# A change to a kernel

A Trainium2 kernel in raw Bass. Each change is traced through the code before it is run; then its result is given, and at the end why.

## The inputs

From the reference program:

~~~python
D_MODEL = 2048
BATCH = 1
SEQ = 256
DEPTH = 1
N_HEADS = 8
HEAD_DIM = 128
ATTN_DIM = N_HEADS * HEAD_DIM
IDX_HEADS = 16
IDX_DIM = 64
TOPK_MAX = 256
Q_BLOCK = 128
NUM_BUCKETS = 32
MAX_DISTANCE = 128
CONV_CH = 1024
CONV_WIDTH = 31
D_FF = 5632
FFN_RES_WEIGHT = 0.5
EPS = 1e-6
IN_SPLITS = (ATTN_DIM,
             ATTN_DIM,
             ATTN_DIM,
             IDX_HEADS * IDX_DIM,
             IDX_DIM,
             IDX_HEADS,
             2 * CONV_CH,
             2 * D_MODEL)
IN_DIM = int(sum(IN_SPLITS))
IN_OFFSETS = tuple(int(o) for o in np.cumsum(IN_SPLITS)[:-1])
kernel_name = "hybrid_dsa_conformer_gated_macaron"
_drawn_inputs = setup_inputs
def setup_inputs(seed: int = 0) -> dict:
    key = jax.random.key(seed)
    ks = iter(jax.random.split(key, 32))
    f32 = jnp.float32
    def w(shape, fan_in):
        return jax.random.normal(next(ks), (DEPTH,) + shape, f32) * fan_in ** -0.5
    def gain(n):
        return 1.0 + 0.05 * jax.random.normal(next(ks), (DEPTH, n), f32)
    def small(n, s=0.02):
        return s * jax.random.normal(next(ks), (DEPTH, n), f32)
    x = jax.random.normal(next(ks), (BATCH, SEQ, D_MODEL), f32)
    rel_bias = 0.5 * jax.random.normal(next(ks), (NUM_BUCKETS, N_HEADS), f32)
    return {
        "x": x,
        "rel_bias": rel_bias,
        "ffn1_pre_g": gain(D_MODEL),
        "ffn1_wg": w((D_MODEL, D_FF), D_MODEL),
        "ffn1_wu": w((D_MODEL, D_FF), D_MODEL),
        "ffn1_wd": w((D_FF, D_MODEL), D_FF),
        "ffn1_post_g": gain(D_MODEL),
        "mix_pre_g": gain(D_MODEL),
        "w_in": w((D_MODEL, IN_DIM), D_MODEL),
        "b_gate": small(2 * D_MODEL, 0.1),
        "w_o": w((ATTN_DIM, D_MODEL), ATTN_DIM),
        "conv_dw": w((CONV_WIDTH, CONV_CH), CONV_WIDTH),
        "conv_dw_b": small(CONV_CH),
        "conv_ln_g": gain(CONV_CH),
        "conv_ln_b": small(CONV_CH),
        "w_pw2": w((CONV_CH, D_MODEL), CONV_CH),
        "w_out": w((D_MODEL, D_MODEL), D_MODEL),
        "mix_post_g": gain(D_MODEL),
        "ffn2_pre_g": gain(D_MODEL),
        "ffn2_wg": w((D_MODEL, D_FF), D_MODEL),
        "ffn2_wu": w((D_MODEL, D_FF), D_MODEL),
        "ffn2_wd": w((D_FF, D_MODEL), D_FF),
        "ffn2_post_g": gain(D_MODEL),
    }
def setup_inputs(seed=0):
    import zlib
    import numpy as np
    out = dict(_drawn_inputs(seed))
    spreads = {}
    factors = {'conv_ln_b': 4.273, 'ffn2_post_g': 3.581}
    for name, (base, spread) in spreads.items():
        noise = np.random.default_rng([zlib.crc32(name.encode()), seed]).standard_normal(out[name].shape)
        drawn = base * np.exp(spread * noise) if base else spread * noise
        out[name] = __import__('jax').numpy.asarray(drawn.astype(out[name].dtype))
    for name, factor in factors.items():
        out[name] = (out[name] * factor).astype(out[name].dtype)
    return out
~~~

## The kernel

This version passes the check below. Parts that the changes do not touch are left out, as marked.

~~~python
import numpy as np
import concourse.bass as bass
from concourse import mybir
from contextlib import ExitStack
P = 128
D = 2048
SEQ = 256
TT = SEQ // P
KT = D // P
FF = 5632
FT = FF // P
CW = 512
EPS = 1e-6
HEADS, HD = 8, 128
IH, IDIM = 16, 64
CONV = 1024
CT = CONV // P
TAPS = 31
PAD = TAPS - 1
TOPK = 64
BUCKETS = 32
RING = 4
SK = 2
BLK = D // CW
KB = CW // P
NH = 2 * BLK
# ... lines 27 to 31 left out
SPAN = 2 * P + P
RELS = 3 * P - 1
Q_AT, K_AT, V_AT, QI_AT = 0, 1024, 2048, 3072
KI_AT = 4096
GLU_AT = KI_AT + IDIM + IH
GATE_AT = GLU_AT + 2 * CONV
NSMALL = IDIM + IH
UP_CHUNKS = FF // CW
UP_SLABS = 2 * KT // SK
DOWN_SLABS = FT // SK
FFN_LEFT = [2, 2]
FFN_SLABS = UP_CHUNKS * UP_SLABS + BLK * DOWN_SLABS
def mix_chunks():
    plan = [("a0", 8, 0), ("gt0", 8, 1), ("kiwi", 4, None), ("a1", 8, 0), ("gt1", 8, 1)]
    plan += [(f"qk{i}", 8, i % 2) for i in range(6)]
# ... lines 47 to 54 stand in the diff
        table[name] = (at, slabs, buf, None if buf is None else freed[buf])
        at += slabs
        if buf is not None:
            freed[buf] += 1
    return table, at, freed
MIX, MIX_END, MIX_FREED = mix_chunks()
SEVEN = (1, 3, 5, 6)
SUMMED = UP_CHUNKS - 1
DOWN_SEVEN = (9, 11, 13, 15, 17, 19)
EXTRA = (5, 7)
SEVEN_OF = (DOWN_SEVEN, DOWN_SEVEN + EXTRA)
# ... lines 66 to 70 left out
CONVERT = {0: (0,), 1: (1,), 2: (2,), 3: (3, 4), 4: (5,), 5: (6,), 6: (7,), 7: (8,), 8: (9,), 10: (10,)}
SEVENS = len(SEVEN) * SUMMED + len(SEVEN_OF[0]) + len(SEVEN_OF[1])
# ... lines 73 to 80 stand in the diff
M1, M5, M6, M7 = range(4)
C11, C21, C12, C22 = range(4)
S5, S6, S3, S7 = range(4)
Z_SUM, P_SUM, R_SUM = range(3)
def build(nc, x, rel_bias, f1_wg, f1_wu, f1_wd, f1_post, w_in, b_gate, w_o, conv_dw,
# ... lines 86 to 90 left out
    with ctx:
        at = [nc.sbuf_base + (-nc.sbuf_base) % 64]
        WORD = 2048
        def sb(name, shape, dt=f32, over=None):
            size = 4 * int(np.prod(shape[1:]))
            size += -size % 32
            off = at[0] if over is None else over
            if over is None:
                at[0] += size
            return nc.alloc_sbuf_tensor_at(name, shape, dt, offset=off), off
        ident, _ = sb("ident", [P, P])
        mean_w, _ = sb("mean_w", [P, P])
        vec, _ = sb("vec", [P, 80])
        fsq, _ = sb("fsq", [P, TT, BLK])
        stat, _ = sb("stat", [P, 56])
        minus_half, _ = sb("minus_half", [P, 1])
        at[0] += -at[0] % WORD
        wsum, _ = sb("wsum", [P, 3, CW])
        wsum_hi, _ = sb("wsum_hi", [P, 3, CW], f32r)
        res, _ = sb("res", [P, TT, D])
        act_hi, o_act = sb("act_hi", [P, NH, TT, 2, P], f32r)
        act_lo, _ = sb("act_lo", [P, NH, TT, 2, P], f32r)
        fout, _ = sb("fout", [P, NH, TT, HW], over=o_act)
        raw, _ = sb("raw", [P, RING, SK * CW])
        whi, _ = sb("whi", [P, RING, SK * CW], f32r)
        wlo, _ = sb("wlo", [P, RING, SK * CW], f32r)
# ... lines 117 to 119 left out
        h_f, _ = sb("h_f", [P, FT, SEQ], over=o_hlo)
        gpost, o_gpost = sb("gpost", [P, D])
        at[0] += 4 * CW
        nat, o_nat = sb("nat", [P, TT, CW])
        sg, o_sg = sb("sg", [P, TT, CW])
        junk, _ = sb("junk", [P, D], over=o_nat)
        bgate, o_bgate = sb("bgate", [P, 2, CW])
        assert o_bgate == o_sg + 4 * TT * CW
        comb, _ = sb("comb", [P, 4, CW], over=o_sg)
        down_wsum_lo, _ = sb("down_wsum_lo", [P, 3, CW], f32r, over=o_nat - 4 * CW)
# ... lines 130 to 132 left out
        extra_full, _ = sb("extra_full", [P, len(EXTRA), SK, SEQ], over=o_ehi)
        extra_sum, _ = sb("extra_sum", [P, len(EXTRA), 4, P], over=o_elo)
        assert o_elo + 16 * P * len(EXTRA) <= o_dsum
        down_hi, _ = sb("down_hi", [P, len(DOWN_SEVEN), 4, P], f32r, over=o_dsum)
        square_out, _ = sb("square_out", [P, TT, CW], over=o_dsum)
        o_dlo = o_dsum + 16 * P * len(DOWN_SEVEN)
        down_lo, _ = sb("down_lo", [P, len(DOWN_SEVEN), 4, P], f32r, over=o_dlo)
        down_sum, _ = sb("down_sum", [P, len(DOWN_SEVEN), 4, P], over=o_dlo)
        assert o_dlo + 16 * P * len(DOWN_SEVEN) <= o_act + 8 * KT * SEQ
        small, _ = sb("small", [P, TT, NSMALL])
        dwt, _ = sb("dwt", [P, CT, TAPS])
        assert at[0] <= nc.sbuf_usable_end, at[0]
        x_t, _ = sb("x_t", [P, NH, TT, 2, P], over=h_end - 4 * KT * SEQ)
        at[0] = o_h
        asum_hi, _ = sb("asum_hi", [P, len(SEVEN), 4, P], f32r)
        asum_lo, o_asum_lo = sb("asum_lo", [P, len(SEVEN), 4, P], f32r)
        asum, _ = sb("asum", [P, len(SEVEN), 4, P], over=o_asum_lo)
        afull, _ = sb("afull", [P, TT, 2, P])
        wsum_lo, _ = sb("wsum_lo", [P, 3, CW], f32r)
        raw_deep, _ = sb("raw_deep", [P, DEEP - RING, SK * CW])
        assert at[0] <= o_hlo, at[0]
        at[0] = o_h
        conv_in, o_cin = sb("conv_in", [P, CT, PAD + SEQ])
# ... lines 156 to 172 stand in the diff
        conv_lo, _ = sb("conv_lo", [P, CT, SEQ], f32r, over=o_cout)
        attn_hi, _ = sb("attn_hi", [P, HEADS, SEQ], f32r, over=o_qi)
# ... lines 175 to 185 stand in the diff
        chan, _ = sb("chan", [P, 2, SEQ], over=o_pt + 4 * SEQ)
        ki_pad, _ = sb("ki_pad", [P, TT, 2, P], over=o_pt)
        small_t, _ = sb("small_t", [NSMALL, SEQ], over=o_pt + 4 * TT * 2 * P)
        dw_rows, _ = sb("dw_rows", [TAPS, CONV], over=o_gconv)
        onehot, _ = sb("onehot", [BUCKETS, RELS + 1], over=o_gconv + 4096)
        relb, _ = sb("relb", [BUCKETS, HEADS], over=o_gconv + 4096 + 4 * (RELS + 1))
        banks = ctx.enter_context(nc.psum_tensor("banks", [P, 8, CW], f32))
        acc = banks[:].rearrange("p (b t) n -> p b t n", t=TT)
        msc = banks[:, 4:8, :]
        blocks = msc.rearrange("p b (c t) -> p (b c) t", t=SEQ)
# ... lines 196 to 204 left out
        def sem(name):
            return ctx.enter_context(nc.semaphore(name))
        raw_full = [sem(f"raw_full{i}") for i in range(DEEP)]
        hi_ready, lo_ready, mm_done = sem("hi_ready"), sem("lo_ready"), sem("mm_done")
        acc_free = [sem("acc_free0"), sem("acc_free1"), sem("acc_free2")]
# ... lines 210 to 218 left out
        wsum_ready, wsumhi_ready, wsumlo_ready, wsum_used = (
            sem("wsum_ready"), sem("wsumhi_ready"), sem("wsumlo_ready"), sem("wsum_used"))
        pair_added = [sem(f"pair_added{i}") for i in range(RING)]
        outer_copied, combined, silu_ready, hidden_ready = (
            sem("outer_copied"), sem("combined"), sem("silu_ready"), sem("hidden_ready"))
        outsum_ready, outhi_ready, outlo_ready, out_gained = (
            sem("outsum_ready"), sem("outhi_ready"), sem("outlo_ready"), sem("out_gained"))
# ... lines 226 to 241 left out
        dots_ready, relu_ready, score_added, score_masked, sel_ready, mask_ready = (
            sem("dots_ready"), sem("relu_ready"), sem("score_added"), sem("score_masked"),
            sem("sel_ready"), sem("mask_ready"))
        logit_psum, max_ready, exp_ready, prob_ready, pt_psum, pt_ready, pv_psum, athi_ready, atlo_ready = (
# ... lines 246 to 251 stand in the diff
            return (NH + TILED) * (p - 1) + (TILED * t + h + 1 if h < TILED else TILED + h + 1)
        def half_count(p, h, t=TT - 1):
# ... lines 254 to 259 left out
        RSTD, RPOST, TMP, MX, NMX, RSUM, RINV, MAX8 = 0, 2, 4, 8, 12, 16, 20, 32
        ffn_base = [0, MIX_END]
        freed0 = [[0, 0], MIX_FREED]
        LAST = [(FFN_SLABS, 1, BLK - 1), (MIX_END, MIX["out3"][2], BLK - 1), (MIX_END + FFN_SLABS, 1, BLK - 1)]
# ... lines 264 to 272 stand in the diff
            one(1, 1)
            with loop(1, SUMMED // 2) as k:
# ... lines 275 to 288 left out
        def loads_behind_up(f, n):
            return n // RING + 1 - UP_LOADS * (f + 1)
        w_up = [(f1_wg, f1_wu), (f2_wg, f2_wu)]
        w_down = [f1_wd, f2_wd]
        def rows(w):
            return w.rearrange("(k p) n -> p k n", p=P)
# ... lines 295 to 298 left out
        def _(sp):
            def load(j, src, slabs_done, kts=SK, width=CW, deep=False):
                if slabs_done is not None:
                    sp.wait_ge(lo_ready, slabs_done)
                dst, full = raw_slot(j, deep)
                sp.dma_start(dst[:, 0:kts * width].rearrange("p (k n) -> p k n", n=width), src).then_inc(full, 16)
# ... lines 305 to 341 left out
            def chunk(name, w, col, width=CW, kts=SK):
                n0, slabs, _, _ = MIX[name]
                for j in range(slabs):
                    load(j, rows(w)[:, j * kts:(j + 1) * kts, col:col + width], n0 + j - RING + 1, kts, width)
# ... lines 346 to 353 left out
            for i in range(2):
                chunk(f"v{i}", w_in, V_AT + i * CW)
            for i in range(BLK):
# ... lines 357 to 365 stand in the diff
            chunk("out3", w_out, (BLK - 1) * CW)
            ffn(1)
# ... lines 368 to 374 left out
        def _(pool):
# ... lines 376 to 411 left out
            for h in range(HEADS):
                pool.wait_ge(mm_done, MIX["qk0"][0] + 4 * h)
                skew = bass.AP(bias_scratch.tensor, h * RELS, [[1, P], [1, SEQ]])
# ... lines 415 to 427 stand in the diff
            load_bgate(2)
            def causal(t, fill_value):
                nc.gpsimd.affine_select(out=t[:, 0:SEQ], in_=t[:, 0:SEQ], compare_op=ALU.is_ge, fill=fill_value,
# ... lines 431 to 454 left out
        def _(act):
# ... lines 456 to 675 left out
            def hi_in(name, j, kts=SK, width=CW):
                n = MIX[name][0] + j
                hi(j, n - RING + 1, loads_behind_up(0, n), kts=kts, width=width)
            def span(name, a, b):
                for j in range(a, b):
                    hi_in(name, j)
            def produced(name):
                n0, slabs, buf, _ = MIX[name]
                act.wait_ge(mm_done, n0 + slabs)
                return buf
# ... lines 686 to 705 left out
            def sigmoid_gate(name, t_out):
                _, _, buf, freed = MIX[name]
                act.wait_ge(acc_free[buf], freed + 1)
                nc.scalar.activation(t_out, t_out, ACT.Sigmoid).then_inc(gate_ready, 1)
# ... lines 710 to 816 left out
            def attend(k):
                if 0 <= k - 2 < HEADS:
                    act.wait_ge(pt_psum, k - 1)
                    if k - 2 >= 2:
                        act.wait_ge(pv_psum, k - 3)
                    nc.scalar.activation(p_t[:, k % 2, :], msc[:, 2, 0:SPAN], ACT.Copy).then_inc(pt_ready, 1)
                if 0 <= k - 3 < HEADS:
                    act.wait_ge(pv_psum, k - 2)
                    nc.scalar.activation(attn_hi[:, k - 3, :], msc[:, 3, SEQ * ((k - 3) % 2):SEQ * ((k - 3) % 2) + SEQ],
                                         ACT.Copy).then_inc(athi_ready, 1)
            def exponentials(k):
                if k < HEADS:
                    lg, s = logit[k % 2], k % 2 * 2
                    act.wait_ge(max_ready, k + 1)
                    nc.scalar.activation(lg[:, 0:SEQ], lg[:, 0:SEQ], ACT.Exp, bias=stat[:, NMX + s:NMX + s + 1],
# ... lines 832 to 851 stand in the diff
                nc.scalar.activation(mix_hi[:, KB * i:KB * i + KB, :], half(i), ACT.Copy).then_inc(mixhi_ready, 1)
# ... lines 853 to 859 stand in the diff
            def out_squares(o, first):
                act.wait_ge(out_gained, o)
# ... lines 862 to 864 left out
            for q in range(KT // SK):
                seven = OUT_SUMMED + OUT_SEVEN.index(q) if q in OUT_SEVEN else None
# ... lines 867 to 888 left out
        def _(dve):
            steps = [0]
            def link(ins):
                steps[0] += 1
                ins.then_inc(dve_step, 1)
                dve.wait_ge(dve_step, steps[0])
# ... lines 895 to 1016 left out
            def ffn(f):
# ... lines 1018 to 1031 left out
                def hidden_of_first():
                    dve.wait_ge(mm_done, base + UP_SLABS)
                    dve.wait_ge(acc_free[0], freed0[f][0] + 1)
                    for t in range(TT):
                        ins = nc.vector.scalar_tensor_tensor(out=nat[:, t, :], in0=acc[:, 1, t, :], scalar=stat[:, RSTD + t:RSTD + t + 1],
                                                             in1=sg[:, t, :], op0=ALU.mult, op1=ALU.mult)
                    ins.then_inc(acc_free[1], 1)
                def hidden(c):
                    dve.wait_ge(silu_ready, SUMMED * f + c)
                    dve.wait_ge(h_psum, UP_CHUNKS * f + c)
                    for t in range(TT):
                        ins = nc.vector.scalar_tensor_tensor(out=nat[:, t, :], in0=comb[:, C12 + t, :], scalar=stat[:, RSTD + t:RSTD + t + 1],
# ... lines 1044 to 1064 left out
                def up_weight_sums(c, q, seven, opens):
# ... lines 1066 to 1068 left out
                    for n in 2 * q, 2 * q + 1:
                        slab, full = raw_slot(n, True)
                        dve.wait_ge(full, 16 * loads_in_up(f, c, n))
                        halves += slab[:, 0:CW], slab[:, CW:2 * CW]
                    b11, b21, b12q, b22 = halves
# ... lines 1074 to 1076 left out
                    sums_of_lower_rows(2 * q, True).then_inc(wsum_ready, 2)
                def weight_sums_lo(seven, low=wsum_lo):
                    dve.wait_ge(wsumhi_ready, seven + 1)
# ... lines 1080 to 1086 stand in the diff
                    dve.wait_ge(combined, combined_count(f, c, 2))
                    nc.vector.tensor_tensor(comb[:, C12:C22 + 1, :], comb[:, C12:C11:-1, :],
                                            comb[:, C22:C22 + 1, :].to_broadcast([P, 2, CW]), ALU.subtract).then_inc(combined, 2)
# ... lines 1090 to 1093 left out
                def summed(c, group):
                    first = isinstance(c, int) and c == 1
                    n0 = base + UP_SLABS * c
# ... lines 1097 to 1212 left out
            def lo_in(name, j, kts=SK, width=CW):
                lo(j, MIX[name][0] + j + 1, kts, width)
# ... lines 1215 to 1229 left out
            def produced(name):
                n0, slabs, buf, _ = MIX[name]
                dve.wait_ge(mm_done, n0 + slabs)
                return buf
# ... lines 1234 to 1245 left out
            def gate_bias(name, g, dst):
                buf = produced(name)
                dve.wait_ge(bgate_full[g % 2], 16 * (g // 2 + 1))
                for t in range(TT):
                    ins = nc.vector.scalar_tensor_tensor(out=dst[:, t, :], in0=acc[:, buf, t, :], scalar=stat[:, RSTD + t:RSTD + t + 1],
                                                         in1=bgate[:, g % 2, :], op0=ALU.mult, op1=ALU.add)
                ins.then_inc(acc_free[buf], 1)
# ... lines 1253 to 1379 left out
            nc.vector.tensor_scalar(addmask[:], addmask[:], MASKED, None, ALU.mult).then_inc(sel_ready, 1)
            dve.wait_ge(bias_full, 32 * HEADS)
            def gate_conv(i):
# ... lines 1383 to 1431 stand in the diff
                dve.wait_ge(raw_full[j % RING], 16 * loads)
                dve.wait_ge(raw_full[(j + 1) % RING], 16 * loads)
                b11, b21, b12, b22 = (raw[:, (j + u) % RING, k * CW:(k + 1) * CW] for u in range(2) for k in range(2))
                nc.vector.tensor_tensor(wsum[:, P_SUM, :], b11, b12, ALU.add).then_inc(wsum_ready, 1)
                dve.wait_ge(wsum_ready, 4 * seven + 1)
                nc.vector.tensor_tensor(wsum[:, R_SUM, :], wsum[:, P_SUM, :], b22, ALU.add).then_inc(wsum_ready, 1)
                nc.vector.tensor_tensor(b12, b12, b22, ALU.add).then_inc(wsum_ready, 1)
# ... lines 1439 to 1445 stand in the diff
                dve.wait_ge(combined, OUT_COMBINED + 2)
                nc.vector.tensor_tensor(comb[:, C12:C22 + 1, :], comb[:, C22:C22 + 1, :].to_broadcast([P, 2, CW]),
# ... lines 1448 to 1454 left out
            n0 = MIX["out1"][0]
# ... lines 1456 to 1488 left out
        def _(pe):
# ... lines 1490 to 1502 left out
            def slab(j, ready, buf, hi_, lo_, first, last, kts=SK, width=CW, opening=False):
                vh, vl = slot_view(whi, j % RING, kts, width), slot_view(wlo, j % RING, kts, width)
                for k in range(kts):
                    kt = first + k
                    o = [acc[:, buf, t, 0:width] for t in range(TT)]
                    if opening and k == 0:
                        pe.wait_ge(first_tile, 1)
                    elif k == opening:
                        pe.wait_ge(hi_ready, ready)
                    for t in range(TT):
                        mm(o[t], k_tile(hi_, kt, t), vh[:, k, :], start=kt == 0, stop=False)
                    for t in range(TT):
                        mm(o[t], k_tile(lo_, kt, t), vh[:, k, :], start=False, stop=False)
                    if k == 0:
                        pe.wait_ge(lo_ready, ready)
                    for t in range(TT):
                        ins = mm(o[t], k_tile(hi_, kt, t), vl[:, k, :], start=False, stop=kt == last)
                ins.then_inc(mm_done, 1)
# ... lines 1521 to 1529 left out
            def transposed(src, block0, tiles, a=0, b=TT, dst=blocks):
                for k in range(tiles):
                    for t in range(a, b):
                        ins = nc.tensor.transpose(dst[:, block0 + k, t * P:(t + 1) * P], src[:, t, k * P:(k + 1) * P], ident[:])
                return ins
# ... lines 1535 to 1684 left out
            def slabs(name, a, b, hi_=act_hi, lo_=act_lo, kts=SK, width=CW):
                n0, count, buf, freed = MIX[name]
                if a == 0:
                    pe.wait_ge(acc_free[buf], freed)
                def args_of(j):
                    return j, n0 + j + 1, buf, hi_, lo_, j * kts, count * kts - 1, kts, width
                ahead = RING if name == f"out{BLK - 1}" else 0
                for j in range(a, b - ahead):
                    slab(*args_of(j))
                if ahead:
                    pe.wait_ge(combined, OUT_COMBINED + 5)
                    last_slabs(2, lambda j: args_of(count - RING + j))
# ... lines 1697 to 1809 left out
            dots(15)
            slabs("gc2", 2, 8)
# ... lines 1812 to 1839 stand in the diff
                    i = OUT_SEVEN.index(q)
                    if i == 0:
                        pe.wait_ge(acc_free[0], MIX["out0"][3] + 1)
                        pe.wait_ge(acc_free[1], MIX["out3"][3])
# ... lines 1844 to 1850 stand in the diff
            pe.wait_ge(combined, OUT_COMBINED + 4)
            slabs("out3", 0, 8, mix_hi, mix_lo)
# ... lines 1853 to 1888 left out
~~~

## The check

Each version is built for the chip and then run in the instruction-level simulator with its race detector on. The run must end, and the outputs must be finite and agree with the reference within bounds. A version can fail by a data race, a semaphore race, a deadlock, NaN or inf, wrong values, a read of memory that it has not written, or a refusal by the build. The simulator fills memory that was never written with NaN and refuses most reads of bytes that still belong to an earlier tile.

## Change 1, to the kernel above

~~~diff
--- before.py
+++ after.py
@@ -47,8 +47,8 @@
     plan += [(f"v{i}", 8, i) for i in range(2)]
     plan += [(f"gc{i}", 8, i % 2) for i in range(BLK)]
     plan += [(f"pw{i}", 4, i % 2) for i in range(BLK)]
-    for i in range(BLK):
-        plan += [(f"ga{i}", 8, 0), (f"wo{i}", 4, 1)]
+    for p in range(BLK // 2):
+        plan += [(f"ga{p}", 16, None), (f"wo{2 * p}", 4, None), (f"wo{2 * p + 1}", 4, None)]
     plan += [("out0", 8, 0), ("out1", 8, None), ("out2", 8, None), ("out3", 8, 1)]
     at, freed, table = FFN_SLABS, list(FFN_LEFT), {}
     for name, slabs, buf in plan:
@@ -73,8 +73,13 @@
 ASUMS = len(SEVEN) + len(DOWN_SEVEN)
 COMBINES = SUMMED + 2
 OUT_SEVEN = (1, 3, 5, 6)
-OUT_SUMMED = SEVENS
-OUT_COMBINED = 5 * COMBINES - 1
+GATE_SEVEN = (3, 5, 6)
+GATE_PAIRS = BLK // 2
+GATE_COMBINED = 5 * COMBINES - 1
+OUT_SUMMED = SEVENS + GATE_PAIRS * len(GATE_SEVEN)
+OUT_COMBINED = GATE_COMBINED + 5 * GATE_PAIRS
+FFN_SUMMED = OUT_SUMMED + len(OUT_SEVEN)
+OUTER = COMBINES + 1 + GATE_PAIRS
 SCRATCH = 2048
 DEEP = 2 * RING
 UP_LOADS = UP_CHUNKS * UP_SLABS // DEEP
@@ -156,17 +161,17 @@
         at[0] += -at[0] % 512
         conv_out, o_cout = sb("conv_out", [P, CT, SEQ])
         qi_t, o_qi = sb("qi_t", [P, IH // 2, SEQ])
-        ki_t, _ = sb("ki_t", [P, 2, SEQ])
+        ki_t, o_ki = sb("ki_t", [P, 2, SEQ])
         q_t, o_q = sb("q_t", [P, HEADS, SEQ])
         k_t, _ = sb("k_t", [P, HEADS, SEQ])
         v_n, _ = sb("v_n", [P, TT, HEADS * HD])
-        bias, _ = sb("bias", [P, HEADS, SPAN])
+        bias, o_bias = sb("bias", [P, HEADS, SPAN])
         gconv, o_gconv = sb("gconv", [P, BLK, TT, CW])
         score, o_score = sb("score", [P, SPAN])
         work, o_work = sb("work", [P, SPAN])
         addmask, _ = sb("addmask", [P, SPAN])
         p_t, o_pt = sb("p_t", [P, 2, SPAN])
-        rel_rows, _ = sb("rel_rows", [HEADS, RELS])
+        rel_rows, o_rel = sb("rel_rows", [HEADS, RELS])
         assert at[0] <= h_end, at[0]
         squares, _ = sb("squares", [P, CT, SEQ], over=o_cin)
         conv_hi, _ = sb("conv_hi", [P, CT, SEQ], f32r, over=o_cin)
@@ -175,11 +180,21 @@
         attn_lo, _ = sb("attn_lo", [P, HEADS, SEQ], f32r, over=o_gpost)
         mix_hi, _ = sb("mix_hi", [P, KT, SEQ], f32r, over=o_q)
         mix_lo, _ = sb("mix_lo", [P, KT, SEQ], f32r, over=o_q + KT * SEQ * 4)
-        out_hi, _ = sb("out_hi", [P, len(OUT_SEVEN), 4, P], f32r, over=o_cin)
-        out_lo, o_olo = sb("out_lo", [P, len(OUT_SEVEN), 4, P], f32r, over=o_cin + 16 * P * len(OUT_SEVEN))
-        out_sum, _ = sb("out_sum", [P, len(OUT_SEVEN), 4, P], over=o_olo)
+        SUM = 16 * P
+        gsum_hi, _ = sb("gsum_hi", [P, len(GATE_SEVEN), 4, P], f32r, over=o_cin)
+        gsum_lo, o_glo = sb("gsum_lo", [P, len(GATE_SEVEN), 4, P], f32r, over=o_cin + SUM * len(GATE_SEVEN))
+        gsum, _ = sb("gsum", [P, len(GATE_SEVEN), 4, P], over=o_glo)
+        gfull, _ = sb("gfull", [P, TT, 2, P], over=o_nat)
+        gate_wsum_lo, _ = sb("gate_wsum_lo", [P, 3, CW], f32r, over=o_score)
+        assert o_score + 12 * CW <= o_rel
+        gbias = [sb("gbias0", [P, CW], over=o_nat - 4 * CW)[0], sb("gbias1", [P, CW], over=o_ki)[0]]
+        gates, _ = sb("gates", [P, 2, TT, CW], over=o_sg)
+        out_at = [o_glo + SUM * len(GATE_SEVEN), o_q + 2 * KT * SEQ * 4, o_cin, o_cin + 2 * SUM]
+        assert out_at[0] + 2 * SUM <= o_qi and out_at[1] + 2 * SUM <= o_bias + 4 * HEADS * SPAN
+        out_hi = [sb(f"out_hi{k}", [P, 4, P], f32r, over=a)[0] for k, a in enumerate(out_at)]
+        out_lo = [sb(f"out_lo{k}", [P, 4, P], f32r, over=a + SUM)[0] for k, a in enumerate(out_at)]
+        out_sum = [sb(f"out_sum{k}", [P, 4, P], over=a + SUM)[0] for k, a in enumerate(out_at)]
         out_wsum_lo, _ = sb("out_wsum_lo", [P, 3, CW], f32r, over=o_gconv)
-        assert o_olo + 16 * P * len(OUT_SEVEN) <= o_qi
         relu_d, _ = sb("relu_d", [P, 2, 2 * SEQ], over=o_sg)
         logit = [sb("logit0", [P, SPAN], over=o_score)[0], sb("logit1", [P, SPAN], over=o_work)[0]]
         ln_rstd, _ = sb("ln_rstd", [P, 1, SEQ], over=o_pt)
@@ -246,6 +261,8 @@
             sem("logit_psum"), sem("max_ready"), sem("exp_ready"), sem("prob_ready"), sem("pt_psum"),
             sem("pt_ready"), sem("pv_psum"), sem("athi_ready"), sem("atlo_ready"))
         bgate_full, gate_ready = [sem("bgate_full0"), sem("bgate_full1")], sem("gate_ready")
+        gsum_ready, gsumhi_ready, gsumlo_ready = sem("gsum_ready"), sem("gsumhi_ready"), sem("gsumlo_ready")
+        gate_biased, attn_gated = sem("gate_biased"), sem("attn_gated")
         mixed_ready, mixed_psum, mixhi_ready, mixlo_ready = sem("mixed_ready"), sem("mixed_psum"), sem("mixhi_ready"), sem("mixlo_ready")
         ROOT_OF_PHASE = [1, 2 + TT, 3 + 2 * TT]
         def res_count(p, h, t=TT - 1):
@@ -264,9 +281,9 @@
         LAST_ADDS = [(0, 2), (2, 4), (4, 6), (6, 7), (7, 8)]
         LEFT = [FFN_LEFT, MIX_FREED, [n + m for n, m in zip(MIX_FREED, FFN_LEFT)]]
         def seven_before(f, c, i=0):
-            return (SEVENS + len(OUT_SEVEN)) * f + len(SEVEN) * (c - 1) + i
+            return FFN_SUMMED * f + len(SEVEN) * (c - 1) + i
         def down_seven(f, half, i=0):
-            return (SEVENS + len(OUT_SEVEN)) * f + len(SEVEN) * SUMMED + len(DOWN_SEVEN) * half + i
+            return FFN_SUMMED * f + len(SEVEN) * SUMMED + len(DOWN_SEVEN) * half + i
         def combined_count(f, c, n):
             return (OUT_COMBINED + 5) * f + 5 * (c - 1) + n
         def summed_chunks(loop, one):
@@ -357,9 +374,12 @@
                 chunk(f"gc{i}", w_in, GATE_AT + D + i * CW)
             for i in range(BLK):
                 chunk(f"pw{i}", w_pw2, i * CW)
-            for i in range(BLK):
-                chunk(f"ga{i}", w_in, GATE_AT + i * CW)
-                chunk(f"wo{i}", w_o, i * CW)
+            for p in range(GATE_PAIRS):
+                for j in range(2 * KT // SK):
+                    col = GATE_AT + (2 * p + j % 2) * CW
+                    load(j, rows(w_in)[:, j // 2 * SK:j // 2 * SK + SK, col:col + CW], MIX[f"ga{p}"][0] + j - RING + 1)
+                for i in (2 * p, 2 * p + 1):
+                    chunk(f"wo{i}", w_o, i * CW)
             chunk("out0", w_out, 0)
             for j in range(2 * KT // SK):
                 load(j, rows(w_out)[:, j // 2 * SK:j // 2 * SK + SK, bass.ts(1 + j % 2, CW)], MIX["out1"][0] + j - RING + 1)
@@ -415,13 +435,15 @@
                 pool.dma_start(bias[:, h, P:SPAN], skew).then_inc(bias_full, 16)
                 skew = bass.AP(bias_scratch.tensor, h * RELS, [[1, P], [1, P]])
                 pool.dma_start(bias[:, h, 0:P], skew).then_inc(bias_full, 16)
-            gates = [f"gc{i}" for i in range(BLK)] + [f"ga{i}" for i in range(BLK)]
             def load_bgate(g):
                 col = (D if g < BLK else 0) + (g % BLK) * CW
-                if g >= 2:
-                    _, _, buf, freed = MIX[gates[g - 2]]
+                dst = bgate[:, g % 2, :] if g < BLK else gbias[g % 2][:]
+                if 2 <= g < BLK:
+                    _, _, buf, freed = MIX[f"gc{g - 2}"]
                     pool.wait_ge(acc_free[buf], freed + 1)
-                pool.dma_start(bgate[:, g % 2, :], b_gate[col:col + CW].rearrange("(o n) -> o n", o=1)
+                elif g >= BLK + 2:
+                    pool.wait_ge(gate_biased, g - BLK - 1)
+                pool.dma_start(dst, b_gate[col:col + CW].rearrange("(o n) -> o n", o=1)
                                .to_broadcast([P, CW])).then_inc(bgate_full[g % 2], 16)
             load_bgate(0)
             load_bgate(1)
@@ -832,20 +854,21 @@
                                          accum_out=stat[:, RSUM + s:RSUM + s + 1])
                     nc.scalar.activation(lg[:, SEQ:SPAN], lg[:, SEQ:SPAN], ACT.Exp, bias=stat[:, NMX + s + 1:NMX + s + 2],
                                          accum_out=stat[:, RSUM + s + 1:RSUM + s + 2]).then_inc(exp_ready, 1)
-            for g in range(24):
-                hi_in(f"pw{g // 4}" if g < 16 else "ga0", g % 4 if g < 16 else g - 16)
+            for g in range(16):
+                hi_in(f"pw{g // 4}", g % 4)
                 if g == 5:
                     sigmoid_gate("gc3", gconv[:, 3])
                 if g % 2 == 1 and g >= 3:
                     attend((g - 3) // 2)
                 if g % 2 == 0 and g >= 4:
                     exponentials((g - 4) // 2)
-            for i in range(BLK):
-                span(f"wo{i}", 0, 4)
-                nxt = f"ga{i + 1}" if i < BLK - 1 else "out0"
-                span(nxt, 0, 2)
-                sigmoid_gate(f"ga{i}", sg[:])
-                span(nxt, 2, 8)
+            def gate_sums_hi(i):
+                act.wait_ge(gsum_ready, i + 1)
+                nc.scalar.activation(gsum_hi[:, i], gsum[:, i], ACT.Copy).then_inc(gsumhi_ready, 1)
+            def sigmoid_attn_gate(i):
+                act.wait_ge(gate_biased, i + 1)
+                nc.scalar.activation(gates[:, i % 2], gates[:, i % 2], ACT.Sigmoid).then_inc(gate_ready, 1)
+            def mix_split(i):
                 act.wait_ge(mixed_psum, i + 1)
                 if i == 0:
                     act.wait_ge(pv_psum, HEADS)
@@ -853,7 +876,52 @@
                 for k, q in enumerate(OUT_SEVEN):
                     if q // 2 == i:
                         act.wait_ge(outsum_ready, k + 1)
-                        nc.scalar.activation(out_hi[:, k], out_sum[:, k], ACT.Copy).then_inc(outhi_ready, 1)
+                        nc.scalar.activation(out_hi[k][:], out_sum[k][:], ACT.Copy).then_inc(outhi_ready, 1)
+            def gate_pair(p):
+                name = f"ga{p}"
+                for q in range(KT // SK):
+                    seven = OUT_SUMMED - len(GATE_SEVEN) * (GATE_PAIRS - p) + GATE_SEVEN.index(q) if q in GATE_SEVEN else None
+                    hi_in(name, 2 * q)
+                    if p == 0 and q < 2:
+                        exponentials(6 + q)
+                    if p == 0 and q == 2:
+                        gate_sums_hi(0)
+                    if p == 0 and q == 3:
+                        attend(10)
+                    if p == 0 and q == 4:
+                        gate_sums_hi(1)
+                    if q in GATE_SEVEN:
+                        act.wait_ge(wsum_ready, 4 * seven + 1)
+                    hi_in(name, 2 * q + 1)
+                    if p == 0 and q < 3:
+                        attend(7 + q)
+                    if p == 0 and q == 4:
+                        gate_sums_hi(2)
+                    if p == 1 and q == 0:
+                        mix_split(0)
+                    if p == 1 and q == 2:
+                        mix_split(1)
+                    if q in GATE_SEVEN:
+                        act.wait_ge(wsum_ready, 4 * seven + 4)
+                        act.wait_ge(wsum_used, seven)
+                        nc.scalar.activation(wsum_hi[:], wsum[:], ACT.Copy).then_inc(wsumhi_ready, 1)
+            for p in range(GATE_PAIRS):
+                gate_pair(p)
+                span(f"wo{2 * p}", 0, 2)
+                act.wait_ge(wsum_used, OUT_SUMMED - len(GATE_SEVEN) * (GATE_PAIRS - 1 - p))
+                nc.scalar.activation(comb[:, C11, :], banks[:, 4 + M1, :], ACT.Copy)
+                nc.scalar.activation(comb[:, C22, :], banks[:, 4 + M5, :], ACT.Copy).then_inc(outer_copied, 1)
+                span(f"wo{2 * p}", 2, 4)
+                span(f"wo{2 * p + 1}", 0, 1)
+                sigmoid_attn_gate(2 * p)
+                span(f"wo{2 * p + 1}", 1, 2)
+                sigmoid_attn_gate(2 * p + 1)
+                span(f"wo{2 * p + 1}", 2, 4)
+            span("out0", 0, 2)
+            mix_split(2)
+            span("out0", 2, 6)
+            mix_split(3)
+            span("out0", 6, 8)
             def hi_out(j):
                 n = MIX["out1"][0] + j
                 hi(j, n - RING + 1, loads_behind_up(0, n))
@@ -1080,7 +1148,7 @@
                     nc.vector.tensor_tensor(low[:], wsum[:], wsum_hi[:], ALU.subtract).then_inc(wsumlo_ready, 1)
                 def combine(c, group):
                     b = 4 * (1 - group)
-                    dve.wait_ge(outer_copied, (COMBINES + 1) * f + c)
+                    dve.wait_ge(outer_copied, OUTER * f + c)
                     nc.vector.tensor_tensor(comb[:, C12, :], comb[:, C11, :], banks[:, b + M6, :], ALU.add).then_inc(combined, 1)
                     dve.wait_ge(combined, combined_count(f, c, 1))
                     nc.vector.tensor_tensor(comb[:, C21, :], comb[:, C12, :], banks[:, b + M7, :], ALU.add).then_inc(combined, 1)
@@ -1383,49 +1451,152 @@
                 buf = produced(f"pw{i}")
                 dve.wait_ge(gate_ready, i + 1)
                 nc.vector.tensor_tensor(gconv[:, i], gconv[:, i], acc[:, buf], ALU.mult).then_inc(acc_free[buf], 1)
-            for g in range(24):
-                lo_in(f"pw{g // 4}" if g < 16 else "ga0", g % 4 if g < 16 else g - 16)
+            for g in range(16):
+                lo_in(f"pw{g // 4}", g % 4)
                 if g == 3:
                     gate_bias("gc3", 3, gconv[:, 3])
                     dve.wait_ge(mask_ready, 1)
-                if g % 4 == 3 and 7 <= g < 20:
+                if g % 4 == 3 and g >= 7:
                     gate_conv(g // 4 - 1)
                 if g % 2 == 1 and g >= 3:
                     attend((g - 3) // 2)
             def out_sums(k, block):
                 a11, a12, a21, a22 = (blocks[:, block + n, t * P:(t + 1) * P] for t in range(TT) for n in range(2))
-                link(nc.vector.tensor_copy(out_sum[:, k, S3, :], a21))
-                link(nc.vector.tensor_tensor(out_sum[:, k, S5, :], out_sum[:, k, S3, :], a22, ALU.subtract))
-                nc.vector.tensor_tensor(out_sum[:, k, S7, :], a11, out_sum[:, k, S3, :], ALU.subtract)
-                link(nc.vector.tensor_tensor(out_sum[:, k, S6, :], out_sum[:, k, S5, :], a11, ALU.subtract))
-                nc.vector.tensor_tensor(out_sum[:, k, S3, :], out_sum[:, k, S6, :], a12, ALU.add).then_inc(outsum_ready, 1)
-            for i in range(BLK):
-                for j in range(4):
-                    lo_in(f"wo{i}", j)
-                gate_bias(f"ga{i}", BLK + i, sg)
-                nxt = f"ga{i + 1}" if i < BLK - 1 else "out0"
-                for j in range(8):
-                    lo_in(nxt, j)
-                    if j == 3:
-                        buf = produced(f"wo{i}")
-                        dve.wait_ge(gate_ready, BLK + i + 1)
-                        nc.vector.tensor_tensor(sg[:], sg[:], acc[:, buf], ALU.mult).then_inc(acc_free[buf], 1)
-                        dve.wait_ge(acc_free[buf], MIX[f"wo{i}"][3] + 1)
-                        if i:
-                            dve.wait_ge(mixed_psum, i)
-                        nc.vector.tensor_tensor(nat[:], sg[:], gconv[:, i], ALU.add).then_inc(mixed_ready, 1)
-                    if j == 7:
-                        dve.wait_ge(mixhi_ready, i + 1)
-                        for k, q in enumerate(OUT_SEVEN):
-                            if q // 2 == i:
-                                out_sums(k, KB * (i % 2) + 2 * (q % 2))
-                        nc.vector.tensor_tensor(mix_lo[:, KB * i:KB * i + KB, :], blocks[:, KB * (i % 2):KB * (i % 2) + KB, :],
-                                                mix_hi[:, KB * i:KB * i + KB, :], ALU.subtract).then_inc(mixlo_ready, 1)
-                        for k, q in enumerate(OUT_SEVEN):
-                            if q // 2 == i:
-                                dve.wait_ge(outhi_ready, k + 1)
-                                nc.vector.tensor_tensor(out_lo[:, k], out_sum[:, k], out_hi[:, k],
-                                                        ALU.subtract).then_inc(outlo_ready, 1)
+                link(nc.vector.tensor_copy(out_sum[k][:, S3, :], a21))
+                link(nc.vector.tensor_tensor(out_sum[k][:, S5, :], out_sum[k][:, S3, :], a22, ALU.subtract))
+                nc.vector.tensor_tensor(out_sum[k][:, S7, :], a11, out_sum[k][:, S3, :], ALU.subtract)
+                link(nc.vector.tensor_tensor(out_sum[k][:, S6, :], out_sum[k][:, S5, :], a11, ALU.subtract))
+                nc.vector.tensor_tensor(out_sum[k][:, S3, :], out_sum[k][:, S6, :], a12, ALU.add).then_inc(outsum_ready, 1)
+            def gate_sums(i):
+                h = GATE_SEVEN[i]
+                if i:
+                    dve.wait_ge(gsum_ready, i)
+                link(nc.vector.tensor_tensor(gfull[:], act_hi[:, h], act_lo[:, h], ALU.add))
+                a11, a12, a21, a22 = (gfull[:, t, k, :] for t in range(TT) for k in range(2))
+                link(nc.vector.tensor_tensor(gsum[:, i, S5, :], a21, a22, ALU.subtract))
+                nc.vector.tensor_tensor(gsum[:, i, S7, :], a21, a11, ALU.subtract)
+                link(nc.vector.tensor_tensor(gsum[:, i, S6, :], gsum[:, i, S5, :], a11, ALU.subtract))
+                nc.vector.tensor_tensor(gsum[:, i, S3, :], gsum[:, i, S6, :], a12, ALU.add).then_inc(gsum_ready, 1)
+            def gate_sums_lo(i):
+                dve.wait_ge(gsumhi_ready, i + 1)
+                nc.vector.tensor_tensor(gsum_lo[:, i], gsum[:, i], gsum_hi[:, i], ALU.subtract).then_inc(gsumlo_ready, 1)
+            def gate_weight_sums(seven, loads, j):
+                dve.wait_ge(wsumlo_ready, seven)
+                dve.wait_ge(raw_full[j % RING], 16 * loads)
+                dve.wait_ge(raw_full[(j + 1) % RING], 16 * loads)
+                s = j % RING
+                b11, b12, b22 = raw[:, s, 0:CW], raw[:, s + 1, 0:CW], raw[:, s + 1, CW:2 * CW]
+                nc.vector.tensor_tensor(b12, b12, b22, ALU.add).then_inc(wsum_ready, 1)
+                dve.wait_ge(wsum_ready, 4 * seven + 1)
+                nc.vector.tensor_tensor(wsum[:, R_SUM, :], b11, b12, ALU.subtract).then_inc(wsum_ready, 1)
+                dve.wait_ge(wsum_ready, 4 * seven + 2)
+                nc.vector.tensor_tensor(wsum[:, Z_SUM:P_SUM + 1, :], wsum[:, R_SUM:R_SUM + 1, :].to_broadcast([P, 2, CW]),
+                                        raw[:, s:s + 2, CW:2 * CW], ALU.add).then_inc(wsum_ready, 2)
+            def gate_pair(p):
+                name = f"ga{p}"
+                for q in range(KT // SK):
+                    seven = OUT_SUMMED - len(GATE_SEVEN) * (GATE_PAIRS - p) + GATE_SEVEN.index(q) if q in GATE_SEVEN else None
+                    if q in GATE_SEVEN:
+                        gate_weight_sums(seven, loads_behind_up(0, MIX[name][0] + 2 * q), 2 * q)
+                    if p == 1 and q == 1:
+                        lo_in(name, 2)
+                        mixed(1)
+                        lo_in(name, 3)
+                        continue
+                    lo_in(name, 2 * q)
+                    if p == 0 and q == 1:
+                        gate_conv(3)
+                    if p == 0 and q == 2:
+                        gate_sums(1)
+                    if p == 0 and q == 3:
+                        attend(10)
+                    lo_in(name, 2 * q + 1)
+                    if p == 0 and q < 3:
+                        attend(7 + q)
+                    if p == 0 and q == 1:
+                        gate_sums(0)
+                    if p == 0 and q == 2:
+                        gate_sums_lo(0)
+                    if q in GATE_SEVEN:
+                        dve.wait_ge(wsumhi_ready, seven + 1)
+                        nc.vector.tensor_tensor(gate_wsum_lo[:], wsum[:], wsum_hi[:], ALU.subtract).then_inc(wsumlo_ready, 1)
+                    if p == 0 and q == 3:
+                        gate_sums(2)
+                    if p == 0 and q == 4:
+                        gate_sums_lo(1)
+                        gate_sums_lo(2)
+                    if p == 1 and q == 0:
+                        mix_split(0)
+                    if p == 1 and q == 2:
+                        mix_split(1)
+            def gate_combine(p):
+                dve.wait_ge(outer_copied, COMBINES + 1 + p)
+                nc.vector.tensor_tensor(comb[:, C12, :], comb[:, C11, :], banks[:, 4 + M6, :], ALU.add).then_inc(combined, 1)
+                dve.wait_ge(combined, GATE_COMBINED + 5 * p + 1)
+                nc.vector.tensor_tensor(comb[:, C21, :], comb[:, C12, :], banks[:, 4 + M7, :], ALU.add).then_inc(combined, 1)
+                dve.wait_ge(combined, GATE_COMBINED + 5 * p + 2)
+                nc.vector.tensor_tensor(comb[:, C12:C22 + 1, :], comb[:, C12:C11:-1, :],
+                                        comb[:, C22:C22 + 1, :].to_broadcast([P, 2, CW]), ALU.subtract).then_inc(combined, 2)
+            def gate_combine_last(p):
+                dve.wait_ge(mm_done, MIX[f"wo{2 * p}"][0])
+                dve.wait_ge(combined, GATE_COMBINED + 5 * p + 4)
+                nc.vector.tensor_tensor(comb[:], comb[:], banks[:, 0:4, :], ALU.add).then_inc(combined, 1)
+            def attn_gate_bias(i):
+                dve.wait_ge(combined, GATE_COMBINED + 5 * (i // 2) + 5)
+                dve.wait_ge(bgate_full[i % 2], 16 * ((BLK + i) // 2 + 1))
+                for t in range(TT):
+                    ins = nc.vector.scalar_tensor_tensor(out=gates[:, i % 2, t, :], in0=gates[:, i % 2, t, :],
+                                                         scalar=stat[:, RSTD + t:RSTD + t + 1],
+                                                         in1=gbias[i % 2][:], op0=ALU.mult, op1=ALU.add)
+                ins.then_inc(gate_biased, 1)
+            def mixed(i):
+                n0, slabs, _, _ = MIX[f"wo{i}"]
+                dve.wait_ge(mm_done, n0 + slabs)
+                dve.wait_ge(gate_ready, BLK + i + 1)
+                nc.vector.tensor_tensor(gates[:, i % 2], gates[:, i % 2], acc[:, 2 + i % 2], ALU.mult).then_inc(attn_gated, 1)
+                _, _, buf, freed = MIX[f"pw{i}"]
+                dve.wait_ge(acc_free[buf], freed + 1)
+                dve.wait_ge(attn_gated, i + 1)
+                if i:
+                    dve.wait_ge(mixed_psum, i)
+                nc.vector.tensor_tensor(nat[:], gates[:, i % 2], gconv[:, i], ALU.add).then_inc(mixed_ready, 1)
+            def mix_split(i):
+                dve.wait_ge(mixhi_ready, i + 1)
+                for k, q in enumerate(OUT_SEVEN):
+                    if q // 2 == i:
+                        out_sums(k, KB * (i % 2) + 2 * (q % 2))
+                nc.vector.tensor_tensor(mix_lo[:, KB * i:KB * i + KB, :], blocks[:, KB * (i % 2):KB * (i % 2) + KB, :],
+                                        mix_hi[:, KB * i:KB * i + KB, :], ALU.subtract).then_inc(mixlo_ready, 1)
+                for k, q in enumerate(OUT_SEVEN):
+                    if q // 2 == i:
+                        dve.wait_ge(outhi_ready, k + 1)
+                        nc.vector.tensor_tensor(out_lo[k][:], out_sum[k][:], out_hi[k][:],
+                                                ALU.subtract).then_inc(outlo_ready, 1)
+            for p in range(GATE_PAIRS):
+                gate_pair(p)
+                first, second = f"wo{2 * p}", f"wo{2 * p + 1}"
+                for j in range(2):
+                    lo_in(first, j)
+                gate_combine(p)
+                for j in range(2, 4):
+                    lo_in(first, j)
+                gate_combine_last(p)
+                attn_gate_bias(2 * p)
+                attn_gate_bias(2 * p + 1)
+                for j in range(3):
+                    lo_in(second, j)
+                mixed(2 * p)
+                lo_in(second, 3)
+            for j in range(2):
+                lo_in("out0", j)
+            mix_split(2)
+            lo_in("out0", 2)
+            mixed(3)
+            for j in range(3, 6):
+                lo_in("out0", j)
+            mix_split(3)
+            for j in range(6, 8):
+                lo_in("out0", j)
             dve.wait_ge(gpost_full, 32)
             def out_weight_sums(seven, loads, j):
                 dve.wait_ge(wsumlo_ready, seven)
@@ -1439,7 +1610,7 @@
                 dve.wait_ge(wsum_ready, 4 * seven + 2)
                 nc.vector.tensor_tensor(wsum[:, Z_SUM, :], wsum[:, R_SUM, :], b21, ALU.add).then_inc(wsum_ready, 1)
             def out_combine():
-                dve.wait_ge(outer_copied, COMBINES + 1)
+                dve.wait_ge(outer_copied, OUTER)
                 nc.vector.tensor_tensor(comb[:, C12, :], comb[:, C11, :], banks[:, M6, :], ALU.add).then_inc(combined, 1)
                 dve.wait_ge(combined, OUT_COMBINED + 1)
                 nc.vector.tensor_tensor(comb[:, C21, :], comb[:, C12, :], banks[:, M7, :], ALU.add).then_inc(combined, 1)
@@ -1812,28 +1983,61 @@
             slabs("gc3", 0, 8)
             attend(0)
             pe.wait_ge(convlo_ready, 1)
-            for g in range(24):
-                if g < 16:
-                    slabs(f"pw{g // 4}", g % 4, g % 4 + 1, conv_hi, conv_lo)
+            for g in range(16):
+                slabs(f"pw{g // 4}", g % 4, g % 4 + 1, conv_hi, conv_lo)
+                if g % 2 == 1:
+                    attend((g + 1) // 2)
+            def gate_pair(p):
+                n0 = MIX[f"ga{p}"][0]
+                for q in range(KT // SK):
+                    if q in GATE_SEVEN:
+                        i = GATE_SEVEN.index(q)
+                        if i == 0 and p == 0:
+                            pe.wait_ge(atlo_ready, HEADS)
+                        elif i == 0:
+                            pe.wait_ge(mixlo_ready, 2)
+                        if p == 0:
+                            pe.wait_ge(gsumlo_ready, i + 1)
+                        acts = [[t[:, q, m, k, :] for t in (act_hi, act_lo)] for m, k in ((0, 0), (0, 1), (1, 1))]
+                        seven_products(OUT_SUMMED - len(GATE_SEVEN) * (GATE_PAIRS - p) + i, n0 + 2 * q + 1, 2 * q % RING, 0,
+                                       i == 0, i == len(GATE_SEVEN) - 1, acts, [gsum_hi[:, i], gsum_lo[:, i]], gate_wsum_lo)
+                    else:
+                        for j in 2 * q, 2 * q + 1:
+                            if q == 0 and p == 0:
+                                _, _, buf, freed = MIX[f"pw{2 + j}"]
+                                pe.wait_ge(acc_free[buf], freed + 1)
+                            elif j == 0:
+                                pe.wait_ge(combined, GATE_COMBINED + 5)
+                            slab(j, n0 + j + 1, j % 2, act_hi, act_lo, SK * q, KT - 1)
+                    if p == 0 and q < 2:
+                        attend(9 + q)
+                    if p == 1 and q == 0:
+                        mix_transpose(1)
+            def mix_transpose(i):
+                pe.wait_ge(mixed_ready, i + 1)
+                transposed(nat[:], KB * (i % 2), KB).then_inc(mixed_psum, 1)
+            def attn_out(i):
+                n0, count, _, _ = MIX[f"wo{i}"]
+                if i % 2 == 0:
+                    pe.wait_ge(outer_copied, COMBINES + 1 + i // 2)
                 else:
-                    slabs("ga0", g - 16, g - 15)
-                if g % 2 == 1 and g < 20:
-                    attend((g + 1) // 2)
-            pe.wait_ge(atlo_ready, HEADS)
-            for i in range(BLK):
-                slabs(f"wo{i}", 0, 4, attn_hi, attn_lo)
-                for j in range(8):
-                    if i < BLK - 1:
-                        slabs(f"ga{i + 1}", j, j + 1)
-                    else:
-                        if j == 6:
-                            pe.wait_ge(mixlo_ready, BLK)
-                        slabs("out0", j, j + 1, mix_hi, mix_lo)
-                    if j == 3:
-                        pe.wait_ge(mixed_ready, i + 1)
-                        if i >= 2:
-                            pe.wait_ge(mixlo_ready, i - 1)
-                        transposed(nat[:], KB * (i % 2), KB).then_inc(mixed_psum, 1)
+                    pe.wait_ge(combined, GATE_COMBINED + 5 * (i // 2) + 2)
+                for j in range(count):
+                    slab(j, n0 + j + 1, 2 + i % 2, attn_hi, attn_lo, SK * j, HEADS - 1)
+                    if i % 2 and j == 1:
+                        mix_transpose(i - 1)
+            for p in range(GATE_PAIRS):
+                gate_pair(p)
+                attn_out(2 * p)
+                attn_out(2 * p + 1)
+            for j in range(8):
+                if j == 0:
+                    pe.wait_ge(combined, GATE_COMBINED + 5 * GATE_PAIRS)
+                if j in (4, 6):
+                    pe.wait_ge(mixlo_ready, BLK - 1 + j // 6)
+                slabs("out0", j, j + 1, mix_hi, mix_lo)
+                if j == 1:
+                    mix_transpose(BLK - 1)
             n0 = MIX["out1"][0]
             for q in range(KT // SK):
                 if q in OUT_SEVEN:
@@ -1844,7 +2048,7 @@
                     pe.wait_ge(outlo_ready, i + 1)
                     acts = [[k_tile(t, 2 * q + k, m) for t in (mix_hi, mix_lo)] for m, k in ((0, 0), (0, 1), (1, 1))]
                     seven_products(OUT_SUMMED + i, n0 + 2 * q + 1, 2 * q % RING, 1, i == 0, i == len(OUT_SEVEN) - 1,
-                                   acts, [out_hi[:, i], out_lo[:, i]], out_wsum_lo)
+                                   acts, [out_hi[i], out_lo[i]], out_wsum_lo)
                 else:
                     for j in 2 * q, 2 * q + 1:
                         slab(j, n0 + j + 1, 2 + j % 2, mix_hi, mix_lo, SK * q, KT - 1)
~~~

### Trace

1. Hunks in order.
- Plan: `ga{p}` has 16 slabs and `wo` 4, both with buffer None.
- Constants: GATE_SEVEN, GATE_COMBINED, OUT_SUMMED, OUT_COMBINED, FFN_SUMMED, OUTER.
- SBUF overlays: gsum, gfull, gate_wsum_lo, gbias, gates, out_hi/lo/sum.
- Semaphores: gsum_ready, gsumhi_ready, gsumlo_ready, gate_biased, attn_gated.
- seven_before, down_seven: new stride. SP: interleaved ga loads.
- Pool: `load_bgate` gets new destinations and waits.
- ACT, DVE, PE: new gate_pair, combine, mixed, mix_split and attn_out schedules. Outer_copied offsets become OUTER.

2. Slab totals. Old: 4×(8+4)=48. New: 2×(16+4+4)=48, so MIX_END and UP loads are unchanged. All starts are multiples of 4, so `j % RING` agrees with `n % RING`, and `raw[:, s:s + 2, ...]` has s of 0 or 2.

3. Algebra of the seven products. Weights: b12 becomes b12+b22, R=b11-b12-b22, Z=R+b21, P=b11-b12. Activations: S5=a21-a22, S7=a21-a11, S6=S5-a11, S3=S6+a12. With U2=M1+M6 and U3=U2+M7, the combine gives C12=U2-M5 and C22=U3-M5. Taking P5=-S5·P, P7=S7·(b12+b22), P3=S3·b22 and P4=-a22·Z, this is Winograd's form with a12, a22, b21, b22 negated: c12=U2-M5+S3·b22, c21=U3+a22·Z, c22=U3-M5. The signs hold.

4. Counts. `wsum_ready` rises by 1+1+2=4 per seven. The first gate seven is OUT_SUMMED-6=SEVENS, which continues FFN1. `combined` rises by 1+1+2+1=5 per pair. `outer_copied`: pair p waits COMBINES+1+p, the output waits OUTER=COMBINES+3, and FFN2 adds OUTER. All agree.

5. Does gsum overwrite live conv data? conv_in is 8×286×4=9152 bytes, padded to 9216. conv_lo begins there. gsum[0] is at 6144..8192 in conv_hi, and gsum[1] reaches conv_lo. `gate_sums(0)` follows `gate_conv(3)` on DVE, whose `produced("pw3")` waits for the last pw matmul. ACT's gsum_hi waits for gsum_ready. Closed.

6. gate_wsum_lo: 6144 bytes from o_score cover score, work, addmask (1536 each) and the first 1536 of p_t, slot 0. Its first write is at p=0, q=3, after DVE's `attend(10)`. Head 7 uses slot 1; ACT's copies out of PV wait on pv_psum. DVE's attend body is left out. PE's use of the new low sums comes after `pe.wait_ge(atlo_ready, HEADS)`. Nothing printed contradicts this order.

7. out tiles: out_at[0] ends 16384 past o_cin, below o_qi at 17408. out_at[1] is bias+8192 to bias+12288, exactly the end. out tiles 2 and 3 reuse gsum; their writes follow `mixhi_ready` 3, hence mixed_psum 3, issued by PE in wo3 after pair 1's products. Ordered.

8. PSUM. Gate slabs use banks 0-3, matching C11, C21, C12, C22. M1, M5, M6, M7 use banks 4-7. Pair 0 waits atlo_ready 8; pair 1 waits mixlo_ready 2. wo0 takes banks 4,5 after outer_copied; wo1 takes 6,7 after `GATE_COMBINED + 2`. Transpose 0 reuses 4,5 after mixed_ready 1, which follows the read of acc[2]. Transpose 3 reuses 6,7 after mixed_ready 4. out0 waits for GATE_COMBINED+10. Bank order is kept.

9. Could ACT's pair-1 copy into comb C11 and C22 destroy gates still being read? mixed(0) and mixed(1) read them before mixed_ready 2. PE waits for that in `mix_transpose(1)` before the products whose wsum_used ACT awaits. Ordered.

10. Deadlock at ga0's start? PE slab 1 waits for gate_conv(3). DVE reaches it after lo_in 2; ACT's hi_in 2 needs only pw3's slab 2. Attend(9) on PE comes after, and DVE's attend(8) comes after gate_conv(3) too. No cycle appears in the printed lines. At the end, mixed(3) waits for mixed_psum 3, which PE has issued in wo3 before out0.

11. gate_sums(i) for i≥1 waits gsum_ready i before rewriting gfull, and `link` guards its chained reads. ACT takes gsum_hi(0) at q=2, after DVE's q=1 production. PE's gsumlo 1, 2, 3 are met by DVE's work at q=2 and q=4.

12. `load_bgate`. The old body made every g≥2 wait for the previous gate bias of that parity:
`_, _, buf, freed = MIX[gates[g - 2]]` with `pool.wait_ge(acc_free[buf], freed + 1)`.
So g=4 waited for gc2's bias and g=5 for gc3's bias. The new tests are `2 <= g < BLK` and `g >= BLK + 2`. For g=4 and g=5 neither holds, so no wait is issued. The destination is now separate, which removes the hazard on bgate, but the semaphore is still `bgate_full[g % 2]`.

13. Does that matter to the counter? Parity 1 carries loads 1, 3, 5, 7. `gate_bias("gc3", 3, ...)` waits `16 * (3 // 2 + 1)`=32, meant to be load 1 plus load 3. If load 5 is in flight beside load 3, its increments count too: load 1 gives 16, and the other 16 may come from any mix of 3 and 5. The Trainium skill's DMA page says just this of two DMAs in flight sharing one semaphore, and completion is not FIFO per issuing engine. Same Pool queue therefore closes nothing. Parity 0 shares its counter too, with loads 2 and 4 and gc2's wait for 32.

14. Could another Pool wait order load 5 after load 3? The calls for g≥3 are left out. A wait on sel_ready would not suffice for parity 1, because DVE increments sel_ready before the pw loop, and gc3's bias, the reader that confirms load 3, is at g==3 inside it. The printed signal after that bias is acc_free, the one no longer awaited at g=5. An unseen Pool wait could still help.

15. gbias1 also lies on ki_t, read by PE up to `dots(15)`. Load 5 needs an order after that; the Pool lines that wait on the scores are left out, so it stays open. gbias0 lies in the spare 2048 bytes below nat, used by down_wsum_lo of FFN1 only.

16. Weighing: arithmetic, banks, overlays and the schedule close. What remains is the removed wait at g=4 and g=5 with a shared counter, first met at gc2's or gc3's wait for 32. The forecast is a semaphore race; a possible unseen Pool wait keeps a pass likely enough to count.

Verdict before the run: it fails with a semaphore race (chance of passing: 42 in 100).

### Result

The version failed with a semaphore race.

~~~text
SemaphoreRace: DVE (I-6918) waits for semaphore $204 bgate_full1 >= 32, which can be met by Pool (I-1735) (incremented it to 32) and also by Pool (I-1744) (incremented it to 48): on hardware the wait may pass after either.
~~~

## Why change 1 failed

Another version passed the same check. Against the failing version (the hunks that bear on the fault; 3 others are left out):

~~~diff
--- before.py
+++ after.py
@@ -262,6 +261,7 @@
             sem("pt_ready"), sem("pv_psum"), sem("athi_ready"), sem("atlo_ready"))
         bgate_full, gate_ready = [sem("bgate_full0"), sem("bgate_full1")], sem("gate_ready")
         gsum_ready, gsumhi_ready, gsumlo_ready = sem("gsum_ready"), sem("gsumhi_ready"), sem("gsumlo_ready")
+        gbias_full = [sem("gbias_full0"), sem("gbias_full1")]
         gate_biased, attn_gated = sem("gate_biased"), sem("attn_gated")
         mixed_ready, mixed_psum, mixhi_ready, mixlo_ready = sem("mixed_ready"), sem("mixed_psum"), sem("mixhi_ready"), sem("mixlo_ready")
         ROOT_OF_PHASE = [1, 2 + TT, 3 + 2 * TT]
@@ -444,7 +444,7 @@
                 elif g >= BLK + 2:
                     pool.wait_ge(gate_biased, g - BLK - 1)
                 pool.dma_start(dst, b_gate[col:col + CW].rearrange("(o n) -> o n", o=1)
-                               .to_broadcast([P, CW])).then_inc(bgate_full[g % 2], 16)
+                               .to_broadcast([P, CW])).then_inc((bgate_full if g < BLK else gbias_full)[g % 2], 16)
             load_bgate(0)
             load_bgate(1)
             load_bgate(2)
@@ -1543,9 +1543,9 @@
                 nc.vector.tensor_tensor(comb[:], comb[:], banks[:, 0:4, :], ALU.add).then_inc(combined, 1)
             def attn_gate_bias(i):
                 dve.wait_ge(combined, GATE_COMBINED + 5 * (i // 2) + 5)
-                dve.wait_ge(bgate_full[i % 2], 16 * ((BLK + i) // 2 + 1))
+                dve.wait_ge(gbias_full[i % 2], 16 * (i // 2 + 1))
                 for t in range(TT):
-                    ins = nc.vector.scalar_tensor_tensor(out=gates[:, i % 2, t, :], in0=gates[:, i % 2, t, :],
+                    ins = nc.vector.scalar_tensor_tensor(out=comb[:, TT * (i % 2) + t, :], in0=comb[:, TT * (i % 2) + t, :],
                                                          scalar=stat[:, RSTD + t:RSTD + t + 1],
                                                          in1=gbias[i % 2][:], op0=ALU.mult, op1=ALU.add)
                 ins.then_inc(gate_biased, 1)
~~~

The wait that failed is `gate_bias("gc3", 3, gconv[:, 3])`: `16 * (g // 2 + 1)` with g=3 gives 32 on `bgate_full[1]`. Loads 1, 3, 5 and 7 all increment that semaphore, so load 3 takes it to 32 and load 5 to 48, the two Pool increments named.

The old `load_bgate` made every g≥2 wait on `acc_free`, so load 5 was held until gc3's bias had run. After the change, g=5 meets neither `2 <= g < BLK` nor `g >= BLK + 2`, and no printed wait holds it. Load 5 has its own destination, but it still increments the shared counter.

The rule, from the message and the DMA page: increments of two transfers in flight on one semaphore mix, and a threshold that counts only one of them does not show which one landed.

The repair adds `gbias_full`, increments it for g≥4, and waits `16 * (i // 2 + 1)`: 16, 16, 32, 32. Loads 6 and 7 wait `gate_biased` 1 and 2, so these waits are unambiguous. That cures it.

A chip can be harmed: on the software path each of the 16 DMA engines posts its +1 separately, so partial increments of load 5 could fill the count while `bgate` is still partly stale. Not run.

The trace in hindsight. The forecast was right. Steps 12 and 13 decided it, with the exact counter and wait value. The result settles step 14's doubt for parity 1: no unseen Pool wait orders load 5. Parity 0 stays open, since the message does not name it.

Step 16 "overlays ... close" is false: `gates` was read in `attn_gate_bias` before any write under that name, its bytes having been written as `comb`, and the check refuses such reads. No step tested this; the repair reads and writes `comb` there. A refusal was likely next, not run.

Step 15 "of FFN1 only" rests on left-out lines; `down_seven(f, half, i=0)` counts both FFNs. Its gbias1 doubt on `ki_t` rested on left-out Pool lines; no printed hunk of the passing version changes that overlay, and three hunks are left out.

To carry over. When a DMA load gets a new destination and its old wait is dropped, check whether it still increments the old semaphore, and whether a reader's earlier threshold can now be met by it.
